# A change to a kernel

A Trainium2 kernel in Tile for eight cores. Each change is traced through the code before it is run; then its result is given, and at the end why.

## The inputs

From the reference program:

~~~python
D_MODEL = 1024
BATCH = 1
SEQ = 2048
DEPTH = 2
GRID_W = 64
CTX_LEN = 256
EPS = 1e-6
GDN_QK_HEADS = 8
GDN_V_HEADS = 16
GDN_HEAD_DIM = 128
GDN_QK_W = GDN_QK_HEADS * GDN_HEAD_DIM
GDN_V_W = GDN_V_HEADS * GDN_HEAD_DIM
GDN_QKV_W = 2 * GDN_QK_W + GDN_V_W
GDN_IN_W = GDN_QKV_W + GDN_V_W + 4 * GDN_V_HEADS
GDN_CHUNK = 64
LRU_W = D_MODEL
LRU_BLOCKS = 4
LRU_BS = LRU_W // LRU_BLOCKS
RG_C = 8.0
CONV_W = 4
CONV_LEFT = 2
N_GDN = (DEPTH + 1) // 2
N_LRU = DEPTH // 2
kernel_name = "hybrid_gdn_rglru_prefix_dit"
~~~

The reference program's inputs, by name, type and shape, before any split over the cores:

~~~text
x: bfloat16 [1, 2048, 1024]
c: bfloat16 [1, 1024]
ctx: bfloat16 [1, 256, 1024]
c_ctx: bfloat16 [1024]
mod_w: bfloat16 [2, 1024, 3072]
mod_b: bfloat16 [2, 3072]
norm_g: bfloat16 [2, 1024]
gdn_w_in: bfloat16 [1, 1024, 6208]
gdn_conv: bfloat16 [1, 4, 4096]
gdn_a_log: bfloat16 [1, 2, 16]
gdn_dt_bias: bfloat16 [1, 2, 16]
gdn_norm_g: bfloat16 [1, 128]
gdn_w_out: bfloat16 [1, 2048, 1024]
lru_w_in: bfloat16 [1, 1024, 2048]
lru_conv_w: bfloat16 [1, 4, 1024]
lru_conv_b: bfloat16 [1, 1024]
lru_w_r: bfloat16 [1, 2, 4, 256, 256]
lru_b_r: bfloat16 [1, 2, 1024]
lru_w_i: bfloat16 [1, 2, 4, 256, 256]
lru_b_i: bfloat16 [1, 2, 1024]
lru_lambda: bfloat16 [1, 2, 1024]
lru_w_out: bfloat16 [1, 1024, 1024]
final_g: bfloat16 [1024]
~~~

## The kernel

This version passes the check below. Parts that the changes do not touch are left out, as marked.

~~~python
# ... lines 1 to 6 stand in the diff
ACT = mybir.ActivationFunctionType
OP = mybir.AluOpType
ALL = ("core_a", "core_b", "hbm")
RG = [list(range(8))]
EPS = 1e-6
# ... lines 12 to 17 stand in the diff
def _bwd_chunk(n):
    return 1 - n if n < 2 else 19 - n
def _rev(t, a, b):
    return t[:, b : (a - 1 if a else None) : -1]
def kernel(tc, ins, outs):
    nc = tc.nc
# ... lines 24 to 26 left out
    pid = nc.sync.partition_id()
# ... lines 28 to 53 left out
    from contextlib import ExitStack
    es = ExitStack()
    cp = es.enter_context(tc.tile_pool(name="const", bufs=1))
    psA = es.enter_context(tc.tile_pool(name="psA", bufs=5, space=PS))
    psS = es.enter_context(tc.tile_pool(name="psS", bufs=3, space=PS))
    def PA(dt=F, n=512):
        return psA.tile([128, n], dt, name="pa", tag="pa")
    def PG():
        return psA.tile([128, 4, 128], F, name="pg", tag="pa")
    def PSq():
        return psS.tile([128, 4, 128], F, name="pq", tag="pq")
# ... lines 65 to 95 left out
    def rows(src):
        return src.rearrange("a (b p) -> (a b) p", p=128)
    nc.scalar.dma_start(out=P0[0:8, :], in_=rows(ins["c"][:]))
    nc.scalar.dma_start(out=P0[8:16, :], in_=ins["c_ctx"][:].rearrange("(b p) -> b p", p=128))
    nc.scalar.dma_start(out=P0[16:22, :], in_=rows(ins["mod_b"][:]))
    nc.scalar.dma_start(out=P0[22:38, :], in_=rows(ins["norm_g"][:]))
# ... lines 102 to 104 left out
    pt0 = PA(BF, 1024)
    nc.tensor.transpose(pt0[:, 0:128], P0[:], IDN)
    nc.vector.tensor_copy(Pc[:], pt0[:, 0:128])
    kk_p = es.enter_context(tc.tile_pool(name="kk", bufs=1))
    o_acc = kk_p.tile([128, NCH, 2, 128], BF, name="o_acc", tag="kA")
    zs = kk_p.tile([128, 2, NCH * 128], BF, name="zs", tag="kB")
    qT = kk_p.tile([128, NCH, 128], BF, name="qT", tag="kC")
    xT = kk_p.tile([128, 8, OWN], BF, name="xT")
    g4 = kk_p.tile([128, NCH, 4], F, name="g4")
    lw = es.enter_context(tc.tile_pool(name="lw", bufs=1))
    es1 = ExitStack()
    gp = es1.enter_context(tc.tile_pool(name="gdn", bufs=1))
    kvt = gp.tile([128, NCH, 3, 128], BF, name="kvt")
    ktok = kvt[:, :, 0, :]
# ... lines 119 to 122 left out
    kqs = gp.tile([128, NCH, 128], BF, name="kqs")
    rk2 = gp.tile([128, NCH], F, name="rk2")
    qbd = []
    for i in range(NQB):
        t = gp.tile([128, 16, 2, 128], BF, name=f"qbd{i}")
        nc.gpsimd.memset(t[:], 0.0)
        qbd.append(t)
    Sst = [gp.tile([128, 4, 128], BF, name=f"S{i}") for i in range(2)]
# ... lines 131 to 134 left out
    neg_eg = gp.tile([128, NCH, 4], F, name="neg_eg")
    kds = gp.tile([128, NCH, 4], F, name="kds")
    glx = gp.tile([128, NCH, 4], F, name="glx")
    es2 = ExitStack()
    wp = es2.enter_context(tc.tile_pool(name="win", bufs=1, side="right"))
    Wg = lw.tile([128, 8, 768], BF, name="Wg", tag="Wg")
# ... lines 141 to 143 left out
    win = ins["gdn_w_in"][0].rearrange("(k p) c -> p k c", p=128)
    hT = lw.tile([128, 8, NCH * 128], BF, name="hT", tag="big")
    diag0 = wp.tile([128, 4, 4, 128], BF, name="diag0")
    es3 = ExitStack()
    xp = es3.enter_context(tc.tile_pool(name="xp", bufs=3))
    xl = ins["x"][0].rearrange("(n p) d -> p n d", p=128)
    xts = {}
    def load_x(c0, nb):
        xt = xp.tile([128, 4, 1024], BF, name="xt", tag="xt")
        src = ins["ctx"][0].rearrange("(n p) d -> p n d", p=128) if c0 == 0 else xl[:, c0 - 2 : c0 - 2 + nb]
        nc.sync.dma_start(out=xt[:, 0:nb], in_=src)
        xts[c0] = xt
    modws = []
    for l in range(2):
        modw = xp.tile([128, 8, 384], BF, name=f"modw{l}", bufs=1)
        nc.sync.dma_start(out=modw[:], in_=ins["mod_w"][l].rearrange("(k p) c -> p k c", p=128))
        modws.append(modw)
# ... lines 161 to 163 left out
    nc.scalar.activation(sct[:], Pc[:, 0:16], ACT.Tanh, scale=0.5)
# ... lines 165 to 168 left out
    pmod = PA()
    first = True
    for l in range(2):
        for t in range(3):
            o0 = t * 4 + l * 2
            for k in range(8):
                nc.tensor.matmul(pmod[:, o0 : o0 + 2], lhsT=modws[l][:, k, t * 128 : t * 128 + 128], rhs=scb[:, k, :], start=first, stop=(k == 7), skip_group_check=True)
                first = False
    mymod = cp.tile([128, 3, 2, 2], F, name="mymod")
    mb = Pc[:, 16:22].rearrange("p (l t) -> p t l", l=2).unsqueeze(3).broadcast_to([128, 3, 2, 2])
# ... lines 179 to 181 left out
    with tc.collective(replica_groups=RG, shared_outs=[modall[:]], sems=1) as cc:
        (recv,) = cc.sems
        inc = cc.remote_dma_broadcast_einops(modall[:], mymod_f, remote_sem=recv, repeat="R p f -> S p R f")
        cc.wait_inc(recv, inc, acquire=[modall[:]])
    with tc.issue_after(mmi.ins):
        nc.vector.memset(Wg[:, :, 0:1], 0.0)
    nc.sync.dma_start(out=Wg[:, :, 0:128], in_=win[:, :, bass.ds(pid * 128, 128)])
    nc.sync.dma_start(out=Wg[:, :, 128:256], in_=win[:, :, bass.ds(1024 + pid * 128, 128)])
    nc.sync.dma_start(out=Wg[:, :, 256:512], in_=win[:, :, bass.ds(2048 + pid * 256, 256)])
    gc_d = ins["gdn_conv"][0]
    gcv = gc_d[:, 0:2048].rearrange("j (s c) -> s j c", s=2)
    for sg in range(2):
        nc.sync.dma_start(out=P2[4 * sg : 4 * sg + 4, :], in_=gcv[sg][:, bass.ds(pid * 128, 128)])
    nc.sync.dma_start(out=P2[8:12, :], in_=gc_d[:, bass.ds(2048 + pid * 256, 128)])
    nc.sync.dma_start(out=P2[12:16, :], in_=gc_d[:, bass.ds(2176 + pid * 256, 128)])
# ... lines 197 to 199 left out
    nc.sync.dma_start(out=P2[16:17, :], in_=ins["gdn_norm_g"][:])
    nc.sync.dma_start(out=P1[32:64, :], in_=rows(ins["lru_conv_w"][0]))
    nc.sync.dma_start(out=P1[64:72, :], in_=rows(ins["lru_conv_b"][:]))
    nc.sync.dma_start(out=P1[72:88, :], in_=rows(ins["lru_b_r"][0]))
# ... lines 204 to 222 left out
    def GATE(l, v, m):
        return MOD[:, 16 + m, 2 * l + v : 2 * l + v + 1]
# ... lines 225 to 231 left out
    rp = es2.enter_context(tc.tile_pool(name="raw", bufs=2, side="right"))
    def hblk(blk):
# ... lines 234 to 245 left out
        sl = slice(c0, c0 + nb)
# ... lines 247 to 251 left out
        for k in range(8):
# ... lines 253 to 257 left out
            dst = hT[:, k, c0 * 128 : (c0 + nb) * 128]
# ... lines 259 to 263 left out
    def inproj(chunks, early=False):
# ... lines 265 to 279 left out
        for m in range(4):
            ps = PI()
            for k in range(8):
                nc.tensor.matmul(ps[:, 0 : hi - lo], lhsT=Wg[:, k, m * 128 : m * 128 + 128], rhs=hT[:, k, lo:hi], start=(k == 0), stop=(k == 7))
            nc.any.tensor_copy(raw[:, m, a0 : a0 + hi - lo], ps[:, 0 : hi - lo])
# ... lines 285 to 287 left out
        for m in (1, 2, 3, 0):
            ps = PI()
            for j in range(4):
                nc.tensor.matmul(ps[:, 0:n], lhsT=diag0[:, m, j, :], rhs=raw[:, m, j : j + n], start=(j == 0), stop=(j == 3))
            th = rp.tile([128, 384], BF, name="th")
            tanh_i.append(nc.scalar.activation(th[:, 0:n], ps[:, 0:n], ACT.Tanh, scale=0.5))
            if m == 0:
                dst = qT[:, c0 : c0 + nb, :].rearrange("p c t -> p (c t)")
            elif m == 1:
                dst = kT[:, 0:nb, :].rearrange("p c t -> p (c t)")
            else:
                dst = vT[:, m - 2, 0:n]
            nc.vector.scalar_tensor_tensor(dst, th[:, 0:n], 1.0, ps[:, 0:n], OP.add, OP.mult)
            yield
        for i, c in enumerate(chunks):
# ... lines 303 to 310 left out
            nc.vector.reciprocal(rk2[:, c : c + 1], sk[:])
            nc.gpsimd.tensor_tensor(irk[:, c : c + 1], sk[:], powh[:, 0:1], OP.pow)
            nc.vector.tensor_copy(kvt[:, c].rearrange("p a d -> p (a d)"), pt[:, 0:384])
            nc.gpsimd.tensor_tensor(vtok[:, c], vtok[:, c], irk[:, c : c + 1].unsqueeze(2).broadcast_to([128, 2, 128]), OP.mult)
# ... lines 315 to 317 left out
            nc.vector.scalar_tensor_tensor(kkf[:, c, :], pk[:, 0, :], rk2[:, c : c + 1], NDIAG, OP.mult, OP.mult)
            nc.scalar.activation(kqs[:, c, :], pk[:, 1, :], ACT.Copy, scale=rk2[:, c : c + 1])
# ... lines 320 to 323 left out
    def zproj(chunks):
        c0, n = chunks[0], len(chunks) * 128
        t0 = c0 * 128
        for m in range(2):
            ps = PA()
            for k in range(8):
                nc.tensor.matmul(ps[:, 0:n], lhsT=Wg[:, k, 512 + m * 128 : 640 + m * 128], rhs=hT[:, k, t0 : t0 + n], start=(k == 0), stop=(k == 7))
            th = rp.tile([128, 384], BF, name="th")
            tanhs.append(nc.scalar.activation(th[:, 0:n], ps[:, 0:n], ACT.Tanh, scale=0.5))
            nc.vector.scalar_tensor_tensor(zs[:, m, t0 : t0 + n], th[:, 0:n], 1.0, ps[:, 0:n], OP.add, OP.mult)
# ... lines 334 to 344 left out
    def both(a, b):
        la = lb = True
        while la or lb:
# ... lines 348 to 350 left out
    def dpart(g):
        while not d_free(g):
            yield
        n0, G = GN[g]
        D = dp.tile([128, 4, 4, 128], BF, name="D", bufs=3)
        Ds[g] = D
        for i in range(G):
# ... lines 358 to 361 left out
            nc.tensor.matmul(pd[:], lhsT=nsT3[0:108, u, :], rhs=E3[0:108, jn : jn + 4].unsqueeze(2).broadcast_to([108, 4, 128]), start=False, stop=False, skip_group_check=True)
            for s in range(4):
                nc.tensor.matmul(pd[:, s, :], lhsT=E3[0:108, jn + s : jn + s + 1].broadcast_to([108, 128]), rhs=gcT3[0:108, u, :], start=False, stop=True, skip_group_check=True)
            nc.scalar.activation(D[:, i], pd[:], ACT.Exp)
            yield
    def vpart(g):
        n0, G = GN[g]
        D = Ds[g]
        vdf = dp.tile([128, 4, G, 32], BF, name="vdf", tag="vdf")
        vdb = dp.tile([128, 2, G, 32], BF, name="vdb", tag="vdb")
        b0, b1 = sorted((_bwd_chunk(n0), _bwd_chunk(n0 + G - 1)))
        for i in range(4):
            q = slice(32 * i, 32 * i + 32)
            kf = kkf[q, n0 : n0 + G, q].unsqueeze(2).broadcast_to([32, G, 2, 32])
            kb = _rev(kkf[q], b0, b1)[:, :, q].unsqueeze(2).broadcast_to([32, G, 2, 32])
            nc.vector.tensor_tensor(vdf[q, 0:2].rearrange("p s g c -> p g s c"), D[q, 0:G, 0:2, q], kf, OP.mult)
            nc.vector.tensor_tensor(vdb[q].rearrange("p s g c -> p g s c"), D[q, 0:G, 2:4, q], kb, OP.mult)
# ... lines 379 to 392 left out
    def back(g, eng):
# ... lines 394 to 398 left out
        for j in range(14, 0, -1):
            w = 15 - j
            eng.tensor_tensor(tmp[0:NB, 0:j, 0:w], xin[0:NB, 0:j, j : j + 1].broadcast_to([NB, j, w]), X[0:NB, j : j + 1, j + 1 : 16].broadcast_to([NB, j, w]), OP.mult)
# ... lines 402 to 414 left out
    def group_a(g, eng):
        yield from dpart(g)
        yield from vpart(g)
        yield from back(g, eng)
    def idle(k):
        for _ in range(k):
            yield
    def until(f):
        while not f():
            yield
    v_done = set()
    def mark(g):
        v_done.add(g)
        yield
    def back2(g):
        yield from back(g, nc.gpsimd)
# ... lines 431 to 436 left out
    def pair(t, n):
        a, b = n, _bwd_chunk(n)
        st = b - a
        e = b + (1 if st > 0 else -1)
        return t[:, a : (e if e >= 0 else None) : st]
    def step(g, n):
        n0, G = GN[g]
        i = n - n0
        D = Ds[g]
        cf, cb_ = n, _bwd_chunk(n)
# ... lines 447 to 449 left out
        Q16 = qb[:, i : 4 * G : G, 0, :]
        T16 = qb[:, i : 4 * G : G, 1, :]
        def d4(t):
            return t.rearrange("p (d h) c -> p d h c", d=2)
        def b4(t):
# ... lines 455 to 472 stand in the diff
            nc.tensor.matmul(pz2[:], lhsT=IDN, rhs=T16, start=True, stop=False, skip_group_check=True)
        for s in range(4):
            nc.tensor.matmul(pz2[:, s, :], lhsT=Q16[:, s, :], rhs=zt[:, s], start=(s == 0 and n < 6), stop=True, skip_group_check=True)
        QT = sq.tile([128, 4, 128], BF, name="QT")
        if n >= 6:
            nc.scalar.copy(QT[:], pz2[:])
        else:
            nc.vector.tensor_tensor(QT[:], pz2[:], T16, OP.add)
        pz3 = PG()
        for s in range(4):
# ... lines 483 to 492 stand in the diff
        py = PG()
        for s in range(4):
            nc.tensor.matmul(py[:, s, :], lhsT=Vo[:, s], rhs=QT[:, s, :], start=(s == 0), stop=True, skip_group_check=True)
        yt = sq.tile([128, 4, 128], BF, name="yt")
        nc.scalar.copy(yt[:], py[:])
# ... lines 498 to 503 stand in the diff
            if pe_add:
                nc.tensor.matmul(pq[:], lhsT=IDN, rhs=Qd[:], start=True, stop=False, skip_group_check=True)
            for s in range(4):
                nc.tensor.matmul(pq[:, s, :], lhsT=yt[:, s], rhs=cur[s], start=(s == 0 and not pe_add), stop=True, skip_group_check=True)
            if pe_add:
                nc.scalar.copy(Qn[:], pq[:])
# ... lines 510 to 514 left out
        for s in range(4):
            nc.tensor.matmul(pw[:, s, :], lhsT=Ke[:, s], rhs=cur[s], start=(s == 0), stop=True, skip_group_check=True)
        wT = sq.tile([128, 4, 128], BF, name="wT")
        nc.scalar.copy(wT[:], pw[:])
        qd = sq.tile([128, 4, 128], BF, name="qd")
        nc.vector.tensor_tensor(d4(qd[:]), d4(ebc[:]), b4(qT), OP.mult)
        yield
        S0, S1 = Sst[n % 2], Sst[(n + 1) % 2]
        pv = PSq()
# ... lines 524 to 527 left out
        ysb = sq.tile([128, 4, 128], BF, name="ysb")
        nc.scalar.copy(ysb[:], pv[:])
        yield
        pS = PSq()
        for s in range(4):
            nc.tensor.matmul(pS[:, s, :], lhsT=Kd[:, s], rhs=ysb[:, s], start=(s == 0), stop=True, skip_group_check=True)
        for s in range(4):
            nc.vector.scalar_tensor_tensor(S1[:, s], S0[:, s], glx[:, n, s : s + 1], pS[:, s, :], OP.mult, OP.add)
        po = PSq()
        for s in range(4):
            nc.tensor.matmul(po[:, s, :], lhsT=S0[:, s], rhs=qd[:, s], start=(s == 0), stop=False, skip_group_check=True)
        for s in range(4):
            nc.tensor.matmul(po[:, s, :], lhsT=ysb[:, s], rhs=Pt[:, s], start=False, stop=True, skip_group_check=True)
        yield
        second = (n == 1) or (n >= 10)
        if second:
            nc.vector.tensor_tensor(pair(o_acc, n), d4(po[:]), pair(o_acc, n), OP.add)
        else:
            nc.scalar.copy(pair(o_acc, n), d4(po[:]))
        yield
    zall = ([0, 1], [2, 3, 4], [5, 6, 7], [8, 9, 10], [11, 12, 13], [14, 15], [16, 17])
    def onorm(ca, cb2):
        sel = slice(ca, cb2 + 1, cb2 - ca)
        oq = fp.tile([128, 2, 2, 128], BF, name="oq")
        nc.vector.tensor_tensor(oq[:], o_acc[:, sel], o_acc[:, sel], OP.mult)
        q2 = fp.tile([128, 2, 128], BF, name="q2")
        nc.scalar.activation(q2[:], qT[:, sel, :], ACT.Square, scale=0.256)
        yield
        pn = PG()
        nc.tensor.matmul(pn[:], lhsT=ones_b[:], rhs=oq[:].rearrange("p a h t -> p (a h) t"), start=True, stop=False, skip_group_check=True)
        for c in range(2):
            nc.tensor.matmul(pn[:, 2 * c : 2 * c + 2], lhsT=ones_b[:], rhs=q2[:, c : c + 1, :].broadcast_to([128, 2, 128]), start=False, stop=True, skip_group_check=True)
        rs = fp.tile([128, 2, 2, 128], F, name="rs")
        rsf = rs[:].rearrange("p a h t -> p (a h) t")
        with tc.issue_after(pre6.ins):
            nc.scalar.activation(rsf, pn[:], ACT.Ln, bias=eps_on[:], scale=1.0 / 128)
        rsb = fp.tile([128, 2, 2, 128], BF, name="rsb")
        nc.scalar.activation(rsb[:], rs[:], ACT.Exp, scale=-0.5)
        yield
        fo = rsb
        nc.vector.tensor_tensor(fo[:], o_acc[:, sel], rsb[:], OP.mult)
        yield
        for a, c in enumerate((ca, cb2)):
# ... lines 571 to 581 stand in the diff
        for _ in g:
            pass
    def mix(a, b, ra=1, rb=1):
        live = [True, True]
        while any(live):
            for q, (g, r_) in enumerate(((a, ra), (b, rb))):
                for _ in range(r_):
                    if live[q] and next(g, "end") == "end":
                        live[q] = False
    def chain(*gs):
        for g in gs:
            yield from g
    pab = PA()
# ... lines 595 to 600 left out
    run(hblk([0, 1]))
    run(hblk([2, 3, 4, 5]))
# ... lines 603 to 609 left out
    run(hblk([14, 15, 16, 17]))
# ... lines 611 to 618 left out
    with tc.issue_after(tanh_i[-1].ins):
        preg = nc.scalar.preload_act_table_set("natural_log_exp_and_others")
    gt = es3.enter_context(tc.tile_pool(name="gates", bufs=1))
# ... lines 622 to 626 left out
    with tc.issue_after(preg.ins):
# ... lines 628 to 632 left out
    def f8(t):
        return t[:].rearrange("p a b c -> p (a b c)").unsqueeze(1).broadcast_to([128, NCH, 8])
# ... lines 635 to 640 left out
    with tc.issue_after(preg.ins):
# ... lines 642 to 645 left out
    with tc.issue_after(preg.ins):
        nc.scalar.activation(lamn[:], lamn[:], ACT.Exp)
    lz = gt.tile([128, NCH, 8], F, name="lz")
    nc.scalar.activation(lz[:], ez[:], ACT.Ln, bias=onec[:])
    sp4 = cp.tile([128, 16], F, name="sp4")
    nc.scalar.activation(sp4[:], lamn[:], ACT.Ln, bias=onec[:])
# ... lines 652 to 660 left out
    for kd, dst in ((0, g4), (1, lbs)):
        src = lz[:].rearrange("p c (d k h) -> p c d k h", d=2, k=2)
        nc.vector.tensor_copy(dst[:, :, 0:2], src[:, :, 0, kd, :])
        nc.vector.tensor_copy(dst[:, 0:2, 2:4], src[:, 1::-1, 1, kd, :])
        nc.vector.tensor_copy(dst[:, 2:18, 2:4], src[:, 17:1:-1, 1, kd, :])
    pcs = PA()
# ... lines 667 to 680 left out
    nc.scalar.activation(kds[:].rearrange("p n s -> p (n s)"), kdt[:], ACT.Exp)
    nc.scalar.activation(glx[:].rearrange("p n s -> p (n s)"), gtot[:], ACT.Exp)
    nc.vector.tensor_scalar(neg_eg[:].rearrange("p n s -> p (n s)"), egt[:], -1.0, None, OP.mult)
    def split_T(srcf, parts, dstT):
        st = gt.tile([128, 2, parts, 36], BF, name="spl", tag="spl", bufs=2)
        cur = srcf
        for i in range(parts):
            s3 = cur.rearrange("p (u c) -> p u c", u=2)
            nc.vector.tensor_copy(st[:, :, i, :], s3)
            if i + 1 < parts:
                nx = gt.tile([128, NCH * 4], F, name="nx", tag="nx", bufs=2)
# ... lines 692 to 694 left out
        for u in range(2):
            pt = PA(BF, 1024)
# ... lines 697 to 702 left out
    pte = PA(BF, 1024)
# ... lines 704 to 708 left out
    dp = es1.enter_context(tc.tile_pool(name="dp", bufs=2, reuse_waits="tile"))
    sq = es1.enter_context(tc.tile_pool(name="seq", bufs=2, reuse_waits="tile"))
    mix(group_a(0, nc.gpsimd), inproj([16, 17], True), 1, 2)
    run(inproj([4, 5], True))
    run(inproj([14, 15], True))
    run(dpart(1))
    run(vpart(1))
    with tc.issue_after(xin_dma[1].ins):
        group_b(0)
    mix(inproj([6, 7], True), chain(idle(4), back(1, nc.gpsimd)))
# ... lines 719 to 721 left out
    def tail():
        yield from inproj([8, 9])
        yield from inproj([10, 11])
        ip_done.append(1)
        fillers.append(chain(vpart(2), dpart(3), vpart(3), idle(2), back2(2), back2(3), until(lambda: 4 in v_done), back2(4)))
        fillers.append(chain(idle(8), dpart(4), vpart(4), idle(6), mark(4)))
        for blk in zall:
# ... lines 729 to 736 stand in the diff
            pt = PA(BF, 1024)
            sl = slice(m * 128, m * 128 + 128)
            nc.tensor.transpose(pt[:, 0:128], xo_t[:, 0, sl], IDN)
            nc.tensor.transpose(pt[:, 128:256], xo_t[:, 1, sl], IDN)
            nc.tensor.transpose(pt[:, 256:294], xo_t[0:38, 2, sl], IDN[0:38, 0:38])
            nc.any.tensor_copy(xT[:, m, 2:258], pt[:, 0:256])
            nc.any.tensor_copy(xT[:, m, 0:2], pt[:, 256:258])
            nc.any.tensor_copy(xT[:, m, 258:294], pt[:, 258:294])
            yield
    def wload():
        for _ in range(6):
            yield
        wo0_d = ins["gdn_w_out"][0].rearrange("(k p) c -> p k c", p=128)
        for k in range(4):
            nc.gpsimd.dma_start(out=Wo0[:, 4 * k : 4 * k + 4], in_=wo0_d[:, 4 * k : 4 * k + 4])
            yield
        xcr = ins["x"][0].rearrange("(r c) d -> c r d", c=64)
        for c in range(8):
            nc.sync.dma_start(out=xo_t[32 * (c % 4) : 32 * (c % 4) + 32, c // 4, :], in_=xcr[bass.ds(pid * 8 + c, 1), :, :].rearrange("a r d -> (a r) d"))
            if c % 2 == 1:
                yield
        nc.sync.dma_start(out=xo_t[0:2, 2, :], in_=xcr[bass.ds((pid * 8 + 63) % 64, 1), 30:32, :].rearrange("a r d -> (a r) d"))
        nc.sync.dma_start(out=xo_t[2:3, 2, :], in_=xcr[bass.ds((pid * 8 + 8) % 64, 1), 0:1, :].rearrange("a r d -> (a r) d"))
        cx = ins["ctx"][0]
        nc.sync.dma_start(out=xo_t[3:5, 2, :], in_=cx[bass.ds((pid * 32 + 254) % 256, 2), :])
        nc.sync.dma_start(out=xo_t[5:37, 2, :], in_=cx[bass.ds(pid * 32, 32), :])
        nc.sync.dma_start(out=xo_t[37:38, 2, :], in_=cx[bass.ds((pid * 32 + 32) % 256, 1), :])
# ... lines 764 to 769 stand in the diff
    nstep = 0
    z = tail()
    zdone = False
    norms = []
# ... lines 774 to 781 stand in the diff
            n = L[0]
# ... lines 783 to 792 stand in the diff
            if L[2] == 3 and n in (5, 9):
                b_want.append(grp[n] + 2)
        while b_want and b_want[0] in a_fin:
            b_done.add(b_want[0])
            group_b(b_want.pop(0))
        for _ in range(0 if zdone else (4 if not ip_done else tick % 2)):
            if next(z, "end") == "end":
                zdone = True
                es2.close()
                Wo0 = lw.tile([128, 16, 1024], BF, name="Wo0", tag="big")
# ... lines 803 to 814 stand in the diff
                fillers.append(chain(onorm(0, 1), ctx_halo()))
                fillers.append(wload())
                break
        for q in (fillers, norms):
# ... lines 819 to 846 stand in the diff
                    nc.gpsimd.dma_start(out=Wri[:, 1, d], in_=ins["lru_w_i"][0][d].rearrange("n (k p) c -> p n k c", p=128))
        nc.gpsimd.dma_start(out=Wo1[:], in_=ins["lru_w_out"][0].rearrange("(k p) c -> p k c", p=128))
        nc.gpsimd.dma_start(out=gbc[:], in_=ins["final_g"][:].unsqueeze(0).broadcast_to([128, 1024]))
    diag1 = lw2.tile([128, 8, 4, 128], BF, name="diag1")
    for m in range(8):
        for j in range(4):
# ... lines 853 to 866 stand in the diff
    for m in range(8):
        nc.tensor.matmul(pnf[:, 0:OWN], lhsT=ones_b[:], rhs=x1q[:, m], start=(m == 0), stop=(m == 7))
    rs1 = hp.tile([128, OWN], F, name="rs1")
    nc.scalar.activation(rs1[:], pnf[:, 0:OWN], ACT.Ln, bias=epst[:], scale=1.0 / 1024)
    nc.scalar.activation(rs1[:], rs1[:], ACT.Exp, scale=-0.5)
    h1 = hp.tile([128, 8, OWN], BF, name="h1")
    for m in range(8):
        nc.vector.tensor_tensor(h1[:, m], x1T[:, m], rs1[:], OP.mult)
        nc.scalar.activation(h1[:, m, 0:HALO], h1[:, m, 0:HALO], ACT.Identity, bias=SHIFT(1, 0, m), scale=SCALE(1, 0, m))
        nc.vector.tensor_scalar(h1[:, m, HALO:OWN], h1[:, m, HALO:OWN], SCALE(1, 1, m), SHIFT(1, 1, m), OP.mult, OP.add)
    xb = hp.tile([128, 8, OWN], BF, name="xb")
    xc = kk_p.tile([128, 8, 288], BF, name="xc", tag="kC")
    hbr = cp.tile([128, 32], F, name="hbr")
    nc.vector.tensor_scalar(hbr[:], Pm[:, 72:104], 0.5, None, OP.mult)
    gp2 = es.enter_context(tc.tile_pool(name="gp2", bufs=2, reuse_waits="tile"))
    avbv = lw.tile([128, 2, 2, 8, 288], F, name="avbv", tag="big")
    av = avbv[:, 0]
    bv = avbv[:, 1]
    tl = bv
    thi = kk_p.tile([128, 2, 8, 288], BF, name="thi", tag="kB")
    rsum = cp.tile([128, 2, 2, 8], F, name="rsum")
    def xpart(nblk):
        mp = slice(2 * nblk, 2 * nblk + 2)
# ... lines 890 to 896 stand in the diff
        for sl in (slice(258, 259), slice(OWN - 1, OWN)):
            nc.vector.tensor_scalar(xb[:, mp, sl], xb[:, mp, sl], owt[:, 1:2], None, OP.mult)
        for m in (2 * nblk, 2 * nblk + 1):
            ps = PSq().rearrange("p a b -> p (a b)")
            for j in range(4):
                nc.tensor.matmul(ps[:, 0:256], lhsT=diag1[:, m, j, :], rhs=xb[:, m, j : j + 256], start=(j == 0), stop=False, skip_group_check=True)
                nc.tensor.matmul(ps[:, 256:288], lhsT=diag1[:, m, j, :], rhs=xb[:, m, HALO + j : HALO + j + 32], start=False, stop=(j == 3), skip_group_check=True)
            nc.vector.tensor_scalar(xc[:, m], ps[:, 0:288], Pm[:, 64 + m : 65 + m], None, OP.add)
    lasts = []
    def gpart(nblk):
        for m in (2 * nblk, 2 * nblk + 1):
            mo = m % 2
            for d in range(2):
                e = d * 8 + m
                for gate in range(2):
                    ps = PA()
                    for k in range(2):
                        nc.tensor.matmul(ps[:, 0:288], lhsT=Wri[:, gate, d, nblk, k, mo * 128 : mo * 128 + 128], rhs=xc[:, 2 * nblk + k], start=(k == 0), stop=(k == 1))
                    bb = hbr[:, gate * 16 + e : gate * 16 + e + 1]
                    if gate == 0:
                        thr = gp2.tile([128, 288], F, name="thr", bufs=3)
                        nc.scalar.activation(thr[:], ps[:, 0:288], ACT.Tanh, bias=bb, scale=0.5, accum_out=rsum[:, d, 1, m : m + 1])
                        nc.vector.tensor_reduce(rsum[:, d, 0, m : m + 1], thr[:, 256:288], mybir.AxisListType.X, OP.add)
                        nc.scalar.activation(av[:, d, m], thr[:], ACT.Exp, bias=nsp4[:, e : e + 1], scale=nsp4[:, e : e + 1])
                        lasts.append(nc.scalar.activation(tl[:, d, m], thr[:], ACT.Tanh, bias=sp4[:, e : e + 1], scale=sp4[:, e : e + 1]))
                    else:
                        lasts.append(nc.scalar.activation(thi[:, d, m], ps[:, 0:288], ACT.Tanh, bias=bb, scale=0.5))
                a2 = gp2.tile([128, 288], F, name="a2")
# ... lines 925 to 947 stand in the diff
    summ = hp.tile([128, 2, 2, 8, 2], F, name="summ")
    for seg in range(2):
# ... lines 950 to 976 stand in the diff
        Aq = gp2.tile([128, 8, 2, 8], F, name="Aq")
        Hq = gp2.tile([128, 8, 2, 8], F, name="Hq")
        for s in range(2):
            rs_ = slice(None) if d == 0 else slice(None, None, -1)
            nc.vector.tensor_copy(Aq[:, :, s, :], sv[:, d, 0, :, s, rs_])
# ... lines 982 to 984 left out
        nc.vector.tensor_tensor_scan(st[:].rearrange("p m s -> p (m s)"), Aq[:].rearrange("p m s R -> p (m s R)"), Hq[:].rearrange("p m s R -> p (m s R)"), 0.0, OP.mult, OP.add)
        oh = owt[:, 2 + 16 * d : 18 + 16 * d].unsqueeze(1).broadcast_to([128, 8, 16])
        nc.vector.tensor_tensor(st[:], st[:], oh, OP.mult)
        nc.vector.tensor_reduce(hin[:, d, :], st[:], mybir.AxisListType.X, OP.add)
    for d in range(2):
        e = 0 if d == 0 else 255
# ... lines 991 to 1008 stand in the diff
        for m in range(8):
            o0 = (m % 2) * 256 + t * 128
            nc.vector.scalar_tensor_tensor(x2b[:, m], pos[m // 2][:, o0 : o0 + 128], GATE(1, 0, m), x1T[:, m, 2 + t * 128 : 130 + t * 128], OP.mult, OP.add)
            if m % 4 == 3:
                nc.scalar.activation(x2q[:, m - 3 : m + 1], x2b[:, m - 3 : m + 1], ACT.Square)
        pn = PSq()
        for m in range(8):
            nc.tensor.matmul(pn[:, 0, 0:1], lhsT=x2q[:, m], rhs=ones_b[:, 0:1], start=(m == 0), stop=(m == 7))
        rs2 = hp.tile([128, 1], F, name=f"rs2{t}")
        nc.vector.tensor_scalar(rs2[:], pn[:, 0, 0:1], 1.0 / 1024, EPS, OP.mult, OP.add)
        nc.gpsimd.tensor_tensor(rs2[:], rs2[:], powc[:, 0:1], OP.pow)
        pt = psS.tile([128, 1024], BF, name="ptf", tag="pq")
        for m in range(8):
# ... lines 1022 to 1032 stand in the diff
~~~

## The check

Each version is built for the chip and then run in the instruction-level simulator with its race detector on. The run must end, and the outputs must be finite and agree with the reference within bounds. A version can fail by a data race, a semaphore race, a deadlock, NaN or inf, wrong values, a read of memory that it has not written, or a refusal by the build. The simulator fills memory that was never written with NaN and refuses most reads of bytes that still belong to an earlier tile. Tile gives a tile its slot at its first write; tiles of one tag take their slots in the order in which the code first writes them, while other ready work may be reordered; a deadlock over slots is found when the kernel is built. The race detector takes semaphore waits and drains, with what follows from them, as order. Queue order serves between TensorE's matmuls and transposes, except in the row-tile case below; on another engine it does not order a compute instruction's write after an earlier compute instruction's read, whatever the distance. It also counts as data races, when nothing orders them, two engines on one PSUM bank and 32-partition quadrant, reads included; two matmuls from different row tiles of one tiling mode into one bank and quadrant; and two Pool instructions in which different Q7 cores both read or both write the same 16 partitions, the cores being counted from each operand's start partition. A wait on an engine's compute instruction covers its earlier compute instructions. Most reads of SBUF or PSUM bytes last written under another tensor's name are refused, padding included.

## Change 1, to the kernel above

~~~diff
--- before.py
+++ after.py
@@ -1,6 +1,7 @@
 import numpy as np
 import ml_dtypes
 import concourse.bass as bass
+from concourse.replica_groups import get_cc_xor_peer_info
 from concourse import mybir
 BF = mybir.dt.bfloat16
 F = mybir.dt.float32
@@ -12,6 +13,9 @@
 NCH = 18
 HALO = 259
 OWN = 294
+N1 = 192
+N2 = OWN - N1
+H2 = 67
 def input_shard_spec():
     return {"mod_w": (None, None, ALL), "mod_b": (None, ALL)}
 NQB = 2
@@ -455,18 +459,14 @@
             return pair(t, n).unsqueeze(2).broadcast_to([128, 2, 2, 128])
         Ot = sq.tile([128, 4, 128], BF, name="Ot")
         Vo = sq.tile([128, 4, 128], BF, name="Vo")
-        Pt = sq.tile([128, 4, 128], BF, name="Pt", bufs=3)
         nc.vector.tensor_tensor(d4(Ot[:]), d4(D[:, i]), b4(kk16), OP.mult)
         nc.vector.tensor_tensor(d4(Vo[:]), d4(D[:, i]), b4(kko), OP.mult)
-        (nc.gpsimd if n >= 10 else nc.vector).tensor_tensor(d4(Pt[:]), d4(D[:, i]), b4(kqs), OP.mult)
         yield
         pz = PG()
         for s in range(4):
             nc.tensor.matmul(pz[:, s, :], lhsT=Ot[:, s], rhs=T16[:, s, :], start=(s == 0), stop=True, skip_group_check=True)
         zt = sq.tile([128, 4, 128], BF, name="zt")
         nc.scalar.copy(zt[:], pz[:])
-        Ke = sq.tile([128, 4, 128], BF, name="Ke")
-        nc.gpsimd.tensor_tensor(d4(Ke[:]), b4(ktok), neg_eg[:, n].rearrange("p (d h) -> p d h", d=2).unsqueeze(3).broadcast_to([128, 2, 2, 128]), OP.mult)
         yield
         pz2 = PG()
         if n >= 6:
@@ -483,10 +483,6 @@
             nc.tensor.matmul(pz3[:, s, :], lhsT=zt[:, s], rhs=Q16[:, s, :], start=(s == 0), stop=True, skip_group_check=True)
         Qd = sq.tile([128, 4, 128], BF, name="Qd")
         nc.vector.tensor_tensor(Qd[:], pz3[:], Q16, OP.add)
-        kds2 = sq.tile([128, 4], F, name="kds2")
-        nc.vector.tensor_tensor(kds2[:].rearrange("p (d h) -> p d h", d=2), kds[:, n].rearrange("p (d h) -> p d h", d=2), pair(rk2, n).unsqueeze(2).broadcast_to([128, 2, 2]), OP.mult)
-        Kd = sq.tile([128, 4, 128], BF, name="Kd", bufs=3)
-        nc.gpsimd.tensor_tensor(d4(Kd[:]), b4(ktok), kds2[:].rearrange("p (d h) -> p d h", d=2).unsqueeze(3).broadcast_to([128, 2, 2, 128]), OP.mult)
         yield
         ebc = sq.tile([128, 4, 128], BF, name="ebc")
         nc.sync.dma_start(out=ebc[:].rearrange("p s t -> p (s t)"), in_=eg_d[n : n + 1].rearrange("n s t -> n (s t)").broadcast_to([128, 512]))
@@ -498,6 +494,17 @@
         yield
         cur = [Qd[:, s, :] for s in range(4)]
         for it in range(3):
+            if it == 0:
+                Ke = sq.tile([128, 4, 128], BF, name="Ke")
+                nc.gpsimd.tensor_tensor(d4(Ke[:]), b4(ktok), neg_eg[:, n].rearrange("p (d h) -> p d h", d=2).unsqueeze(3).broadcast_to([128, 2, 2, 128]), OP.mult)
+            elif it == 1:
+                kds2 = sq.tile([128, 4], F, name="kds2")
+                nc.vector.tensor_tensor(kds2[:].rearrange("p (d h) -> p d h", d=2), kds[:, n].rearrange("p (d h) -> p d h", d=2), pair(rk2, n).unsqueeze(2).broadcast_to([128, 2, 2]), OP.mult)
+                Kd = sq.tile([128, 4, 128], BF, name="Kd")
+                nc.gpsimd.tensor_tensor(d4(Kd[:]), b4(ktok), kds2[:].rearrange("p (d h) -> p d h", d=2).unsqueeze(3).broadcast_to([128, 2, 2, 128]), OP.mult)
+            else:
+                Pt = sq.tile([128, 4, 128], BF, name="Pt")
+                (nc.gpsimd if n >= 10 else nc.vector).tensor_tensor(d4(Pt[:]), d4(D[:, i]), b4(kqs), OP.mult)
             pq = PG()
             Qn = sq.tile([128, 4, 128], BF, name="Qn", tag="Qn", bufs=4)
             pe_add = it < (0 if n < 6 else 1 if n < 10 else 2)
@@ -571,11 +578,15 @@
             for h in range(2):
                 zc = zs[:, h, c * 128 : c * 128 + 128]
                 if c < 2:
-                    dst = sendb[:, 4 * c : 4 * c + 4, h, HALO + 2 : HALO + 34]
+                    dst = sendb2[:, 4 * c : 4 * c + 4, h, H2 + 2 : H2 + 34]
                     nc.gpsimd.tensor_tensor(dst, fo[:, a, h].rearrange("p (S t) -> p S t", S=4), zc.rearrange("p (S t) -> p S t", S=4), OP.mult)
                 else:
                     r0 = 2 * (c - 2)
-                    dst = sendb[:, :, h, 2:258].rearrange("p S (c r) -> p S c r", r=32)[:, :, :, r0 : r0 + 2]
+                    if 4 <= r0 < 28:
+                        dst = sendb1[:, :, h].rearrange("p S (c r) -> p S c r", r=24)[:, :, :, r0 - 4 : r0 - 2]
+                    else:
+                        r8 = r0 if r0 < 4 else r0 - 24
+                        dst = sendb2[:, :, h, 2:66].rearrange("p S (c r) -> p S c r", r=8)[:, :, :, r8 : r8 + 2]
                     eng = nc.gpsimd if (h == 0 and a == 0) else nc.vector
                     eng.tensor_tensor(dst, fo[:, a, h].rearrange("p (r S c) -> p S c r", r=2, S=8), zc.rearrange("p (r S c) -> p S c r", r=2, S=8), OP.mult)
     def run(g):
@@ -729,8 +740,8 @@
             yield from zproj(blk)
     def ctx_halo():
         for h in range(2):
-            nc.vector.tensor_copy(sendb[:, 1:8, h, HALO : HALO + 2], sendb[:, 0:7, h, HALO + 32 : HALO + 34])
-            nc.gpsimd.tensor_copy(sendb[:, 0:7, h, HALO + 34 : HALO + 35], sendb[:, 1:8, h, HALO + 2 : HALO + 3])
+            nc.vector.tensor_copy(sendb2[:, 1:8, h, H2 : H2 + 2], sendb2[:, 0:7, h, H2 + 32 : H2 + 34])
+            nc.gpsimd.tensor_copy(sendb2[:, 0:7, h, H2 + 34 : H2 + 35], sendb2[:, 1:8, h, H2 + 2 : H2 + 3])
         yield
     def xtrans():
         for m in range(8):
@@ -764,6 +775,23 @@
         for _ in range(6):
             yield
         yield from xtrans()
+    def exchange(src, n, o0):
+        dst = rcv[:, o0 : o0 + 16 * n].rearrange("p (S f) -> p S f", S=8)
+        with tc.collective(replica_groups=RG, shared_outs=[dst], sems=1) as cc:
+            (recv,) = cc.sems
+            inc = cc.remote_dma_broadcast_einops(dst, src[:].rearrange("p S h t -> p S (h t)"), remote_sem=recv, rearrange="R p S f -> S p R f")
+            cc.wait_inc(recv, inc, acquire=[dst])
+    def oproj(m, n, o0):
+        ps = PA()
+        for k in range(16):
+            nc.tensor.matmul(ps[:, 0:n], lhsT=Wo0[:, k, m * 128 : m * 128 + 128], rhs=rcv[:, o0 + k * n : o0 + k * n + n], start=(k == 0), stop=(k == 15))
+        return ps
+    def oproj1():
+        for m in range(8):
+            ps = oproj(m, N1, 0)
+            xv = xT[:, m, 2:258].rearrange("p (c r) -> p c r", r=32)[:, :, 4:28]
+            nc.vector.scalar_tensor_tensor(xv, ps[:, 0:N1].rearrange("p (c r) -> p c r", r=24), GATE(0, 0, m), xv, OP.mult, OP.add)
+            yield
     grp = {n: g for g, (n0, G) in enumerate(GN) for n in range(n0, n0 + G)}
     live = []
     tick = 0
@@ -774,8 +802,9 @@
     b_want = []
     b_done = {0, 1}
     fillers = []
-    while nstep < 18 or live or norms or fillers:
-        if nstep < 18 and tick % 4 == 0 and grp[nstep] in b_done:
+    rcv = None
+    while nstep < 18 or live or norms or len(fillers) > 1:
+        if nstep < 18 and tick % 3 == 0 and grp[nstep] in b_done:
             live.append([nstep, step(grp[nstep], nstep), 0])
             nstep += 1
         for L in list(live):
@@ -783,10 +812,10 @@
             if next(L[1], "end") == "end":
                 live.remove(L)
                 if n >= 10:
-                    norms.append(onorm(_bwd_chunk(n), n))
+                    norms.append(chain(onorm(_bwd_chunk(n), n), mark(100 + n)))
                 continue
             L[2] += 1
-            if L[2] == 1:
+            if L[2] == 7:
                 s0_done.add(n)
             if L[2] == 3 and n == 1:
                 b_want.append(2)
@@ -803,12 +832,13 @@
                 es4 = ExitStack()
                 op = es4.enter_context(tc.tile_pool(name="own", bufs=1, reuse_waits="tile"))
                 xo_t = lw.tile([128, 3, 1024], BF, name="xo_t", tag="Wg")
-                sendb = op.tile([128, 8, 2, OWN], BF, name="sendb")
+                sendb1 = op.tile([128, 8, 2, N1], BF, name="sendb1")
+                sendb2 = op.tile([128, 8, 2, N2], BF, name="sendb2")
                 for h in range(2):
-                    nc.gpsimd.memset(sendb[:, 0:1, h, 0:2], 0.0)
-                    nc.gpsimd.memset(sendb[:, 7:8, h, 258:259], 0.0)
-                    nc.gpsimd.memset(sendb[:, 0:1, h, HALO : HALO + 2], 0.0)
-                    nc.gpsimd.memset(sendb[:, 7:8, h, HALO + 34 : HALO + 35], 0.0)
+                    nc.gpsimd.memset(sendb2[:, 0:1, h, 0:2], 0.0)
+                    nc.gpsimd.memset(sendb2[:, 7:8, h, 66:67], 0.0)
+                    nc.gpsimd.memset(sendb2[:, 0:1, h, H2 : H2 + 2], 0.0)
+                    nc.gpsimd.memset(sendb2[:, 7:8, h, H2 + 34 : H2 + 35], 0.0)
                 fp = es4.enter_context(tc.tile_pool(name="fin", bufs=2, reuse_waits="tile"))
                 with tc.issue_after(tanhs[-1].ins):
                     pre6 = nc.scalar.preload_act_table_set("natural_log_exp_and_others")
@@ -819,28 +849,30 @@
             for g in list(q[:3]):
                 if next(g, "end") == "end":
                     q.remove(g)
+        if 115 in v_done:
+            v_done.remove(115)
+            rcv = lw.tile([128, 16 * OWN], BF, name="rcv", tag="Wg")
+            exchange(sendb1, N1, 0)
+            fillers.append(chain(idle(5), oproj1()))
         tick += 1
     for h in range(2):
-        lasth = nc.vector.tensor_copy(sendb[:, 1:8, h, 0:2], sendb[:, 0:7, h, 256:258])
-        nc.scalar.copy(sendb[:, 0:7, h, 258:259], sendb[:, 1:8, h, 2:3])
-    rcv = lw.tile([128, 8, 2 * OWN], BF, name="rcv", tag="Wg")
-    sb3 = sendb[:].rearrange("p S h t -> p S (h t)")
-    with tc.collective(replica_groups=RG, shared_outs=[rcv[:]], sems=1) as cc:
-        (recv,) = cc.sems
-        inc = cc.remote_dma_broadcast_einops(rcv[:], sb3, remote_sem=recv, rearrange="R p S f -> S p R f")
-        trig = [q for q in nc.cur_bb.bb.instructions if "Remote" in type(q).__name__ or "Remote" in str(getattr(q, "opcode", ""))][-1]
-        cc.wait_inc(recv, inc, acquire=[rcv[:]])
+        nc.vector.tensor_copy(sendb2[:, 1:8, h, 0:2], sendb2[:, 0:7, h, 64:66])
+        nc.scalar.copy(sendb2[:, 0:7, h, 66:67], sendb2[:, 1:8, h, 2:3])
+    exchange(sendb2, N2, 16 * N1)
+    trig = [q for q in nc.cur_bb.bb.instructions if "Remote" in type(q).__name__ or "Remote" in str(getattr(q, "opcode", ""))][-1]
+    while fillers:
+        run(fillers.pop(0))
     es4.close()
     es1.close()
     lw2 = es.enter_context(tc.tile_pool(name="lw2", bufs=1, reuse_waits="tile"))
-    Wi1 = lw2.tile([128, 8, 2048], BF, name="Wi1", tag="Wi1")
+    Wi1 = [lw2.tile([128, 8, 1024], BF, name=f"Wi1_{i}", tag=f"Wi1_{i}") for i in range(2)]
     wi1_d = ins["lru_w_in"][0].rearrange("(k p) c -> p k c", p=128)
     Wri = lw2.tile([128, 2, 2, 4, 2, 256], BF, name="Wri")
     Wo1 = lw2.tile([128, 8, 1024], BF, name="Wo1")
     gbc = lw2.tile([128, 1024], BF, name="gbc")
     with tc.issue_after(trig):
         for h in range(2):
-            nc.gpsimd.dma_start(out=Wi1[:, :, 1024 * h : 1024 * h + 1024], in_=wi1_d[:, :, 1024 * h : 1024 * h + 1024])
+            nc.gpsimd.dma_start(out=Wi1[h][:], in_=wi1_d[:, :, 1024 * h : 1024 * h + 1024])
             if h == 0:
                 for d in range(2):
                     nc.gpsimd.dma_start(out=Wri[:, 0, d], in_=ins["lru_w_r"][0][d].rearrange("n (k p) c -> p n k c", p=128))
@@ -853,14 +885,15 @@
             nc.vector.tensor_scalar(diag1[:, m, j, :], IDN, Pm[:, 32 + j * 8 + m : 33 + j * 8 + m], None, OP.mult)
     hp = es.enter_context(tc.tile_pool(name="hp", bufs=1, reuse_waits="tile"))
     f1 = es.enter_context(tc.tile_pool(name="f1", bufs=2, reuse_waits="tile"))
-    x1T = kk_p.tile([128, 8, OWN], F, name="x1T", tag="kA")
+    x1T = xT
     x1q = hp.tile([128, 8, OWN], BF, name="x1q", tag="u4")
     for m in range(8):
-        ps = PA()
-        for k in range(16):
-            nc.tensor.matmul(ps[:, 0:OWN], lhsT=Wo0[:, k, m * 128 : m * 128 + 128], rhs=rcv[:, k // 2, (k % 2) * OWN : (k % 2) * OWN + OWN], start=(k == 0), stop=(k == 15))
-        nc.vector.scalar_tensor_tensor(x1T[:, m, 0:HALO], ps[:, 0:HALO], GATE(0, 0, m), xT[:, m, 0:HALO], OP.mult, OP.add)
-        nc.vector.scalar_tensor_tensor(x1T[:, m, HALO:OWN], ps[:, HALO:OWN], GATE(0, 1, m), xT[:, m, HALO:OWN], OP.mult, OP.add)
+        ps = oproj(m, N2, 16 * N1)
+        for dst, a, b, w in ((xT[:, m, 0:6], 0, 6, 0), (xT[:, m, 30:254].rearrange("p (c r) -> p c r", r=32)[:, :, 0:8], 6, 62, 0), (xT[:, m, 254:259], 62, 67, 0), (xT[:, m, HALO:OWN], 67, 102, 1)):
+            src = ps[:, a:b]
+            if b - a == 56:
+                src = src.rearrange("p (c r) -> p c r", r=8)
+            nc.vector.scalar_tensor_tensor(dst, src, GATE(0, w, m), dst, OP.mult, OP.add)
         nc.scalar.activation(x1q[:, m], x1T[:, m], ACT.Square)
     pn = PG()
     pnf = pn[:].rearrange("p a b -> p (a b)")
@@ -890,7 +923,7 @@
         for m in (2 * nblk, 2 * nblk + 1):
             ps = PA()
             for k in range(8):
-                nc.tensor.matmul(ps[:, 0:OWN], lhsT=Wi1[:, k, m * 128 : m * 128 + 128], rhs=h1[:, k], start=(k == 0), stop=(k == 7))
+                nc.tensor.matmul(ps[:, 0:OWN], lhsT=Wi1[0][:, k, m * 128 : m * 128 + 128], rhs=h1[:, k], start=(k == 0), stop=(k == 7))
             nc.vector.tensor_copy(xb[:, m], ps[:, 0:OWN])
         for sl in (slice(0, 2), slice(HALO, HALO + 2)):
             nc.vector.tensor_scalar(xb[:, mp, sl], xb[:, mp, sl], owt[:, 0:1], None, OP.mult)
@@ -925,23 +958,12 @@
                 nc.gpsimd.tensor_tensor(a2[:], av[:, d, m], av[:, d, m], OP.mult)
                 nc.vector.scalar_tensor_tensor(tl[:, d, m], a2[:], 1.0, tl[:, d, m], OP.add, OP.mult)
                 nc.vector.scalar_tensor_tensor(thi[:, d, m], thi[:, d, m], 1.0, xc[:, m], OP.add, OP.mult)
-    gz = hp.tile([128, 8, 256], BF, name="gz", tag="u3")
-    def zpart(m):
-        ps = PSq().rearrange("p a b -> p (a b)")
-        for k in range(8):
-            nc.tensor.matmul(ps[:, 0:256], lhsT=Wi1[:, k, 1024 + m * 128 : 1152 + m * 128], rhs=h1[:, k, 2:258], start=(k == 0), stop=(k == 7))
-        th = f1.tile([128, 256], F, name="th1")
-        lasts.append(nc.scalar.activation(th[:], ps[:, 0:256], ACT.Tanh, scale=0.5))
-        nc.vector.tensor_scalar(th[:], th[:], 0.25, 0.25, OP.mult, OP.add)
-        nc.vector.tensor_tensor(gz[:, m], th[:], ps[:, 0:256], OP.mult)
     xpart(0)
     xpart(1)
     for nblk in range(4):
         gpart(nblk)
         if nblk + 2 < 4:
             xpart(nblk + 2)
-        zpart(2 * nblk)
-        zpart(2 * nblk + 1)
     nc.vector.tensor_tensor(rsum[:, :, 1], rsum[:, :, 1], rsum[:, :, 0], OP.subtract)
     nc.vector.tensor_scalar(rsum[:, :, 1], rsum[:, :, 1], 256.0, None, OP.add)
     nc.vector.tensor_scalar(rsum[:, :, 0], rsum[:, :, 0], 32.0, None, OP.add)
@@ -950,27 +972,40 @@
         nc.vector.tensor_tensor(rsum[:, :, seg], rsum[:, :, seg], nsp4[:].rearrange("p (d m) -> p d m", d=2), OP.mult)
     with tc.issue_after(lasts[-1].ins):
         lastx = nc.scalar.activation(summ[:, :, :, :, 0], rsum[:], ACT.Exp)
-    hv = lw2.tile([128, 2, 8, 288], F, name="hv", tag="Wi1")
+    hv = [kk_p.tile([128, 8, 288], F, name="hv0", tag="kA"), lw2.tile([128, 8, 288], F, name="hv1", tag="Wi1_0")]
     for q in range(4):
         mq = slice(2 * q, 2 * q + 2)
         with tc.issue_after(lastx.ins):
-            nc.scalar.activation(bv[:, :, mq], bv[:, :, mq], ACT.Sqrt)
+            lastq = nc.scalar.activation(bv[:, :, mq], bv[:, :, mq], ACT.Sqrt)
         for m in range(2 * q, 2 * q + 2):
             for d in range(2):
                 (nc.vector if d == 0 else nc.gpsimd).tensor_tensor(bv[:, d, m], thi[:, d, m], bv[:, d, m], OP.mult)
                 for seg, (s0, s1) in enumerate(((256, 288), (0, 256))):
                     sl = slice(s0, s1) if d == 0 else slice(s1 - 1, (s0 - 1) if s0 else None, -1)
-                    nc.vector.tensor_tensor_scan(hv[:, d, m, sl], av[:, d, m, sl], bv[:, d, m, sl], 0.0, OP.mult, OP.add)
+                    nc.vector.tensor_tensor_scan(hv[d][:, m, sl], av[:, d, m, sl], bv[:, d, m, sl], 0.0, OP.mult, OP.add)
+    gz = hp.tile([128, 8, 256], BF, name="gz", tag="u3")
+    yv = hp.tile([128, 8, 256], BF, name="yv")
+    for m in range(8):
+        ps = PSq().rearrange("p a b -> p (a b)")
+        for k in range(8):
+            nc.tensor.matmul(ps[:, 0:256], lhsT=Wi1[1][:, k, m * 128 : m * 128 + 128], rhs=h1[:, k, 2:258], start=(k == 0), stop=(k == 7))
+        th = f1.tile([128, 256], F, name="th1")
+        with tc.issue_after(lastq.ins):
+            nc.scalar.activation(th[:], ps[:, 0:256], ACT.Tanh, scale=0.5)
+        nc.scalar.activation(yv[:, m], th[:], ACT.Copy, bias=0.25, scale=0.25)
+        nc.scalar.copy(gz[:, m], ps[:, 0:256])
     for d in range(2):
         for seg, (s0, s1) in enumerate(((256, 288), (0, 256))):
             e = s1 - 1 if d == 0 else s0
-            nc.vector.tensor_copy(summ[:, d, seg, :, 1], hv[:, d, :, e])
+            nc.vector.tensor_copy(summ[:, d, seg, :, 1], hv[d][:, :, e])
     sall = hp.tile([128, 8, 64], F, name="sall")
     sf = summ[:].rearrange("p d s m a -> p (d s m a)")
     with tc.collective(replica_groups=RG, shared_outs=[sall[:]], sems=1) as cc:
         (recv,) = cc.sems
         inc = cc.remote_dma_broadcast_einops(sall[:], sf, remote_sem=recv, repeat="R p f -> S p R f")
         cc.wait_inc(recv, inc, acquire=[sall[:]])
+    for m in range(8):
+        nc.gpsimd.tensor_tensor(gz[:, m], gz[:, m], yv[:, m], OP.mult)
     sv = sall[:].rearrange("p R (d s m a) -> p d a m s R", d=2, s=2, m=8)
     hin = hp.tile([128, 2, 8], F, name="hin")
     for d in range(2):
@@ -991,18 +1026,18 @@
         t1 = gp2.tile([128, 8], F, name="t1")
         nc.vector.tensor_tensor(t1[:], av[:, d, :, e], hin[:, d, :], OP.mult)
         nc.vector.tensor_tensor(bv[:, d, :, e], bv[:, d, :, e], t1[:], OP.add)
-    yv = hp.tile([128, 8, 256], BF, name="yv")
     for m in range(8):
-        nc.vector.tensor_tensor_scan(hv[:, 0, m, 0:256], av[:, 0, m, 0:256], bv[:, 0, m, 0:256], 0.0, OP.mult, OP.add)
-        nc.vector.tensor_tensor_scan(hv[:, 1, m, 255::-1], av[:, 1, m, 255::-1], bv[:, 1, m, 255::-1], 0.0, OP.mult, OP.add)
-        nc.gpsimd.tensor_tensor(hv[:, 0, m, 0:256], hv[:, 0, m, 0:256], hv[:, 1, m, 0:256], OP.add)
-        nc.gpsimd.tensor_tensor(yv[:, m], hv[:, 0, m, 0:256], gz[:, m], OP.mult)
+        nc.vector.tensor_tensor_scan(hv[0][:, m, 0:256], av[:, 0, m, 0:256], bv[:, 0, m, 0:256], 0.0, OP.mult, OP.add)
+        nc.vector.tensor_tensor_scan(hv[1][:, m, 255::-1], av[:, 1, m, 255::-1], bv[:, 1, m, 255::-1], 0.0, OP.mult, OP.add)
+        nc.gpsimd.tensor_tensor(hv[0][:, m, 0:256], hv[0][:, m, 0:256], hv[1][:, m, 0:256], OP.add)
+        nc.gpsimd.tensor_tensor(yv[:, m], hv[0][:, m, 0:256], gz[:, m], OP.mult)
     ov = out_dram.rearrange("(r R t c) d -> t c r R d", R=8, t=2, c=4)
     fallb = lw.tile([128, 2, 8, 1024], BF, name="fallb", tag="big")
     pos = [PA() for _ in range(4)]
     for k in range(8):
         for m in range(8):
             nc.tensor.matmul(pos[m // 2][:, (m % 2) * 256 : (m % 2) * 256 + 256], lhsT=Wo1[:, k, m * 128 : m * 128 + 128], rhs=yv[:, k], start=(k == 0 and m % 2 == 0), stop=(k == 7), skip_group_check=True)
+    fins = []
     for t in range(2):
         x2b = hp.tile([128, 8, 128], BF, name=f"x2b{t}")
         x2q = hp.tile([128, 8, 128], BF, name=f"x2q{t}")
@@ -1022,11 +1057,20 @@
             nc.tensor.transpose(pt[:, m * 128 : m * 128 + 128], x2b[:, m], IDN)
         fin = hp.tile([128, 1024], BF, name=f"fin{t}")
         nc.vector.scalar_tensor_tensor(fin[:], pt[:], rs2[:], gbc[:], OP.mult, OP.mult)
-        fall = fallb[:, t]
-        with tc.collective(replica_groups=RG, shared_outs=[fall], sems=1) as cc:
-            (recv,) = cc.sems
-            inc = cc.remote_dma_broadcast_einops(fall, fin[:], remote_sem=recv, repeat="R p f -> S p R f")
-            cc.wait_inc(recv, inc, acquire=[fall])
+        fins.append(fin)
+    with tc.collective(replica_groups=RG, shared_outs=[fallb[:]], sems=2) as cc:
+        for arm in tc.SwitchCoreId([mybir.EngineType.Pool]):
+            rank = arm.logical % 8
+            peer = [get_cc_xor_peer_info(arm.logical - rank + r_, r_, node_id_4=arm.node_id_4) for r_ in range(8)]
+            if not rank:
+                cc.wait_entry_barrier(synchronizes=[fallb[:, :, 1:8]])
+            for t in range(2):
+                if rank:
+                    cc.remote_dma(fallb[:, t, rank, :], fins[t][:], remote_sem=cc.sems[t], pid=peer[rank].peer_pid, routing_id=peer[rank].peer_routing_id, dma_engine_mask=peer[rank].peer_dma_mask)
+                else:
+                    cc.wait_inc(cc.sems[t], sum(bin(p.peer_dma_mask).count("1") for p in peer[1:]), acquire=[fallb[:, t, 1:8]])
+    for t in range(2):
+        nc.vector.tensor_copy(fallb[:, t, 0, :], fins[t][:])
         for c in range(4):
-            (nc.sync if c % 2 == 0 else nc.scalar).dma_start(out=ov[t, c], in_=fall[32 * c : 32 * c + 32])
+            (nc.sync if c % 2 == 0 else nc.scalar).dma_start(out=ov[t, c], in_=fallb[32 * c : 32 * c + 32, t])
     es.close()
~~~

### Trace

1. Hunks, in diff order.
   - An import of `get_cc_xor_peer_info`; constants N1=192, N2=102, H2=67.
   - `step`: `Ke`, `kds2`/`Kd`, `Pt` move into the `it` loop; `Kd` and `Pt` drop from 3 buffers to 2.
   - `onorm`, `ctx_halo`: `sendb` becomes `sendb1`/`sendb2`.
   - New `exchange`, `oproj`, `oproj1`; `rcv` (tag "Wg") is made inside the loop.
   - Loop: `tick % 3`, `s0_done` at `L[2] == 7`, `len(fillers) > 1`, mark 115.
   - After the loop: second exchange, fillers drained, `Wi1` split into two tiles.
   - `x1T = xT`; four-piece output projection.
   - `zpart` becomes a later loop on ScalarE; `hv` becomes two tiles (tags "kA", "Wi1_0").
   - Final collective: a broadcast becomes `SwitchCoreId` arms with `cc.remote_dma`; `fallb` keeps tag "big".

2. Can two buffers of `Kd` and `Pt` jam at a step every 3 ticks? The step's segments: 1 Ot/Vo, 2 zt, 3 Qd, 4 ebc/py/yt, 5 to 7 the `it` loop (its yield lies in the unprinted 510-514), 8 wT/qd, 9 ysb, 10 pS/po, 11 `o_acc`. Ke is written in 5 and presumably read in 8; Kd 6 to 10; Pt 7 to 10; Vo 1 to 4; ebc 4 to 8. With two slots the reuse comes two steps, so 6 ticks, later, and `for L in list(live)` runs older steps first. The longest span is 4. No write has to overtake a reader.

3. `Pt` reads `D[:, i]` later. Does the producer of a later D still follow? `if L[2] == 7: s0_done.add(n)` fires after segment 7, where `Pt` is written. The body of `d_free` is not printed; the moved threshold matches the moved read. `b_want` at 3 still follows the last Q16/T16 reads, in segment 3.

4. Packing. `4 <= r0 < 28` means c = 4 to 15, so 24 rows by 8 columns = 192 = N1. The rest: 2 halo, 8*8=64 at 2:66, 1 at 66, then 35 at 67:102, total 102 = N2. For r0=0 r8=0; r0=2 gives 2; r0=28 gives 4; r0=30 gives 6. The left halo source 64:66 is column 7, r8 6 and 7, that is rows 30 and 31, the old 256:258. This agrees.

5. Unpacking. `xT[:, m, 0:6]` takes ps 0:6: halo and column 0 rows 0 to 3. `xT[:, m, 30:254]` is 7 blocks of 32; the first 8 of block 0 are xT 30 to 37, column 0 rows 28 to 31 and column 1 rows 0 to 3, which are ps 6 to 13. The last piece, 254:259, takes ps 62:67. The context piece is 35 to 35 with gate index 1. `oproj1` covers rows 4 to 27. Every element is added once. `rcv` is 16*294*2 = 9408 B in a tag of 12288 B, and k=2R+h matches `(h t)` inside each sender's block.

6. Is `sendb1` complete when 115 is marked? n=15 pairs with chunk 4; pairs n=10 to 14 enter `norms` earlier, with equal length, and run at least in step. The mark follows `onorm(4, 15)`. Complete in code order.

7. Could `rcv` overtake `xo_t` on tag "Wg"? Step 15 starts no earlier than tick 45 and its norm ends no earlier than near tick 60. `wload` writes `xo_t` from about its tenth advance and transposes by about its twentieth. The start of `wload` depends on unprinted yields of `zproj` and `inproj`; an estimate near tick 40 gives first writes near 50 and transposes from 60, against `oproj1` near 67 or later after `idle(5)`. The printed lines neither break nor fully close this order.

8. `hv0` on "kA": 8*288*4 = 9216 B, exactly `o_acc`'s 18*2*128*2 = 9216 B; `o_acc` is last read by the norms. `hv1` has 9216 B in `Wi1[0]`'s 16384 B, after the `xpart` reads. Each scan first covers 0:256 and 256:288, so reads of `hv` meet written bytes. `yv` is written as the gate, read into `gz`, then overwritten; Tile orders the tracked accesses. The gate is 0.25*th+0.25 times ps, as before, rounded to bf16 once more. `x1T` in bf16 also costs some rounding, small against a bf16 output.

9. Final collective, by rank. `peer[r_]` is the xor peer of core base+r_ under xor r_, which is core base+0. A core of rank r≠0 runs `cc.remote_dma(fallb[:, t, rank, :], fins[t][:], ..., pid=peer[rank].peer_pid, ...)` for t=0,1. For r=1 the peer is 1 xor 1 = 0; for r=4 it is 0; for r=7 it is 0. Only core 0 receives, in slots 1 to 7, and only its arm has `cc.wait_inc`. The sum over `peer[1:]` fits seven senders on each of two separate semaphores, so no wait is shared between t values.

10. What do cores 1 to 7 hold in `fallb`? The removed broadcast `repeat="R p f -> S p R f"` filled all eight slots on every core, followed by a wait on every core. Now the only local write is `nc.vector.tensor_copy(fallb[:, t, 0, :], fins[t][:])`, slot 0. Nothing sends to those cores, so slots 1 to 7 have no writer there.

11. Is the read confined to core 0? The closing lines stand outside the `arm` loop: `(nc.sync if c % 2 == 0 else nc.scalar).dma_start(out=ov[t, c], in_=fallb[32 * c : 32 * c + 32, t])`. On every core this reads all 8 slots. For t=0, c=0 on core 1 it reads partitions 0 to 31, slots 0 to 7, of which only slot 0 was written.

12. What bytes lie there? `fallb` is 2*8*1024*2 = 32768 B in tag "big", bufs=1. The preceding tile is `avbv`, 2*2*8*288*4 = 36864 B, which covers it and was written as `av`/`bv`. Bytes last written under `avbv`'s name are read as `fallb`. `shared_outs=[fallb[:]]` may satisfy the build's bookkeeping, but puts no bytes in cores 1 to 7. Whether unused outputs of those cores would be compared is not printed; the refused read does not need that comparison.

13. Weighing. The earlier hunks trace through, with filler timing in step 7 the one open point. The gather to rank 0 with an unconditional eight-slot store is met on every schedule on cores 1 to 7. The forecast is a refused read of another tile's leftover data, at the output DMAs. The remaining doubt is how those seven cores' stores are treated.

Verdict before the run: it reads memory that it has not written, or goes out of bounds (chance of passing: 35 in 100).

### Result

The version read memory that it had not written, or went out of bounds.

~~~text
concourse.bass_interp.WorkerFailure: Worker process crashed during simulation: 2 (exit code 1)
Worker 2 raised RuntimeError: Attempt to read data for sbuf tensor fallb_5761 (id: 673) accessed memory that's potentially conflicting with
- avbv_5081 (line 915, id: 615)
~~~

## Trying a fix

Steps 10 to 12 found it: `fallb_5761` is `fallb`, read on worker 2 by the closing stores, and `avbv_5081` is the earlier "big" tile. Every core stores eight slots, so every core must receive eight; masking the seven stores would leave their outputs unwritten.

~~~diff
--- before.py
+++ after.py
@@ -1060,16 +1060,8 @@
         fins.append(fin)
     with tc.collective(replica_groups=RG, shared_outs=[fallb[:]], sems=2) as cc:
-        for arm in tc.SwitchCoreId([mybir.EngineType.Pool]):
-            rank = arm.logical % 8
-            peer = [get_cc_xor_peer_info(arm.logical - rank + r_, r_, node_id_4=arm.node_id_4) for r_ in range(8)]
-            if not rank:
-                cc.wait_entry_barrier(synchronizes=[fallb[:, :, 1:8]])
-            for t in range(2):
-                if rank:
-                    cc.remote_dma(fallb[:, t, rank, :], fins[t][:], remote_sem=cc.sems[t], pid=peer[rank].peer_pid, routing_id=peer[rank].peer_routing_id, dma_engine_mask=peer[rank].peer_dma_mask)
-                else:
-                    cc.wait_inc(cc.sems[t], sum(bin(p.peer_dma_mask).count("1") for p in peer[1:]), acquire=[fallb[:, t, 1:8]])
+        for t in range(2):
+            inc = cc.remote_dma_broadcast_einops(fallb[:, t], fins[t][:], remote_sem=cc.sems[t], repeat="R p f -> S p R f")
+            cc.wait_inc(cc.sems[t], inc, acquire=[fallb[:, t]])
     for t in range(2):
-        nc.vector.tensor_copy(fallb[:, t, 0, :], fins[t][:])
         for c in range(4):
             (nc.sync if c % 2 == 0 else nc.scalar).dma_start(out=ov[t, c], in_=fallb[32 * c : 32 * c + 32, t])
~~~

Each half is pushed into all eight slots of every core, and each store waits for its own semaphore, so no byte of `avbv` is read as `fallb`. The single collective, its two semaphores and `fins` stay. New risk: two broadcasts inside one collective is a form not printed before, and its bookkeeping may be refused. The slots take no new space. A race in the earlier hunks, hidden by the stopped run, is the other risk; a pass is likelier than not. Chance of passing: 72 in 100.

The patched version passed the check.

The run confirms that `fallb` is now filled before every core's stores; the patched version was not run on a chip. The patch cures the fault and adds no excess order. It gives up the gather to rank 0, though not the shared collective or its two semaphores. "every core must receive eight" is too strong: the stores could instead be confined to core 0, if the other cores' outputs are not needed, which is not printed.

## Why change 1 failed

The deciding rule is the check's own: most reads of SBUF or PSUM bytes last written under another tensor's name are refused, and these stores' reads of `fallb` are among them. A wait cannot supply them. `cc.wait_inc` only declares a count, and the join pads the other arms up to core 0's total, so on ranks 1 to 7 that count does not hold the stores back for good, and no data comes.

Before the change the `repeat=` broadcast filled every slot on every core, with the stores waiting for it.

On a chip, ranks 1 to 7 would store stale values. Whether that harms depends on whether `out_dram` is shared or their copies are used, which is not printed (not run).

The trace in hindsight. The forecast was right, for the real cause. Steps 9 to 12 decided it.

Step 8 is false in "rounded to bf16 once more": both factors, `yv` and `gz`, are now rounded to bf16 before the product, so there are two extra roundings.

Step 7 rested on an estimate over left-out lines. The patched version keeps those lines, as it does the packing and the `hv` split, so the simulator accepts them together, though no run tested them alone; the final gather is not among what it keeps. On step 13's doubt, the refusal shows that the stores of those cores are checked as reads. Whether their outputs are compared stays open.

To carry over. When a broadcast to all cores becomes a gather to one, list for each core which slots still have a writer, and check that every later read on a core stays within the slots that have a writer on that core.
